# A change to a kernel

A Trainium2 kernel in raw Bass. Each change is traced through the code before it is run; then its result is given, and at the end why.

## The inputs

From the reference program:

~~~python
D_MODEL = 1024
BATCH = 1
SEQ = 1024
DEPTH = 1
DEC_BATCH = 8
DEC_SEQ = 1
PAST_LEN = 1024
PAGE_SIZE = 128
HEAD_DIM = 64
A_HEADS = 8
A_KV_HEADS = 4
A_GROUP = A_HEADS // A_KV_HEADS
D_ATTN = A_HEADS * HEAD_DIM
IDX_HEADS = 8
IDX_DIM = 64
TOPK_MAX = 256
Q_BLOCK = 128
N_BUCKETS = 32
MAX_DISTANCE = 128
H_HEADS = 8
H_KEY = 64
H_VAL = 64
D_HKEY = H_HEADS * H_KEY
D_HGRN = H_HEADS * H_VAL
HG_CHUNK = 64
D_MIX = D_ATTN + D_HGRN
EPS = 1e-6
SPLIT_WIDTHS = (D_ATTN, A_KV_HEADS * HEAD_DIM, A_KV_HEADS * HEAD_DIM, D_ATTN,
                IDX_HEADS * IDX_DIM, IDX_HEADS, IDX_DIM,
                D_HKEY, D_HKEY, D_HGRN, D_HGRN)
D_IN = sum(SPLIT_WIDTHS)
kernel_name = 'hymba_dsa_hgrn2_step'
F32 = jnp.float32
_drawn_inputs = setup_inputs
def setup_inputs(seed: int = 0) -> dict:
    key = jax.random.key(seed)
    ks = jax.random.split(key, 16)
    n_pages = PAST_LEN // PAGE_SIZE
    n_pool = (DEC_BATCH * n_pages * 5) // 4
    nrm = jax.random.normal
    page_table = jax.random.permutation(ks[0], n_pool)[:DEC_BATCH * n_pages]
    page_table = page_table.reshape(DEC_BATCH, n_pages).astype(jnp.int32)
    return {
        'x_prompt': nrm(ks[1], (BATCH, SEQ, D_MODEL), F32),
        'x_sample': nrm(ks[2], (DEC_BATCH, DEC_SEQ, D_MODEL), F32),
        'cache_k': nrm(ks[3], (DEPTH, n_pool, PAGE_SIZE, A_KV_HEADS, HEAD_DIM), F32),
        'cache_v': nrm(ks[4], (DEPTH, n_pool, PAGE_SIZE, A_KV_HEADS, HEAD_DIM), F32),
        'cache_ik': nrm(ks[5], (DEPTH, n_pool, PAGE_SIZE, IDX_DIM), F32),
        'state_hgrn': 0.5 * nrm(ks[6], (DEPTH, DEC_BATCH, H_HEADS, H_KEY, H_VAL), F32),
        'page_table': page_table,
        'rel_bias': 0.5 * nrm(ks[7], (N_BUCKETS, A_HEADS), F32),
        'ln_g': 1.0 + 0.1 * nrm(ks[8], (DEPTH, D_MODEL), F32),
        'w_in': nrm(ks[9], (DEPTH, D_MODEL, D_IN), F32) * D_MODEL ** -0.5,
        'q_norm_g': 1.0 + 0.1 * nrm(ks[10], (DEPTH, HEAD_DIM), F32),
        'k_norm_g': 1.0 + 0.1 * nrm(ks[11], (DEPTH, HEAD_DIM), F32),
        'hgrn_lb': nrm(ks[12], (DEPTH + 1, D_HKEY), F32),
        'hgrn_norm_g': 1.0 + 0.1 * nrm(ks[13], (DEPTH, H_VAL), F32),
        'w_out': nrm(ks[14], (DEPTH, D_MIX, D_MODEL), F32) * D_MIX ** -0.5,
    }
def setup_inputs(seed=0):
    import zlib
    import numpy as np
    out = dict(_drawn_inputs(seed))
    spreads = {}
    factors = {'rel_bias': 3.125, 'q_norm_g': 8.0}
    for name, (base, spread) in spreads.items():
        noise = np.random.default_rng([zlib.crc32(name.encode()), seed]).standard_normal(out[name].shape)
        drawn = base * np.exp(spread * noise) if base else spread * noise
        out[name] = __import__('jax').numpy.asarray(drawn.astype(out[name].dtype))
    for name, factor in factors.items():
        out[name] = (out[name] * factor).astype(out[name].dtype)
    return out
~~~

## The kernel

This version passes the check below. Parts that the changes do not touch are left out, as marked.

~~~python
import numpy as np
import concourse.bass as bass
from concourse import mybir
from contextlib import ExitStack
F32 = mybir.dt.float32
F32R = mybir.dt.float32r
BF16 = mybir.dt.bfloat16
F16 = mybir.dt.float16
I32 = mybir.dt.int32
ACT = mybir.ActivationFunctionType
ALU = mybir.AluOpType
AX = mybir.AxisListType
P = 128
D = 1024
KC = D // P
# ... lines 16 to 28 left out
EPS = 1e-6
# ... lines 30 to 45 left out
NUO = D // UW
# ... lines 47 to 85 left out
KEYS_ROWS_AT, SAMPLE_AT, SAMPLE_SUM_AT = 5, 22, 23
# ... lines 87 to 114 left out
def hymba_step(nc, x_prompt, x_sample, w_main, w_ix, cache_kt, cache_v, cache_ikt, state, pages,
# ... lines 116 to 118 left out
    with ExitStack() as ctx:
# ... lines 120 to 147 left out
        STAT = sb("x_stats", [4, NT + 1])
# ... lines 149 to 159 left out
        BITI = sb("bit", [ROUNDS], I32)
# ... lines 161 to 166 left out
        SQK = sb("qk_square_sums", [3, NT + 1, 12])
# ... lines 168 to 206 left out
        XB, _e = over(S0, ("x_rows", [6, D], F32))
# ... lines 208 to 225 left out
        JA, _ = over(JK0, ("square_junk", [D], BF16))
# ... lines 227 to 231 left out
        XB2, _ = over(I0 + IH // 2 * (T - 2 * P) * 4, ("x_rows_2", [3, D], F32))
# ... lines 233 to 327 left out
        def inverse_root(eng, link, out, x, tmp, done=None):
            link(eng.tensor_scalar(out.bitcast(I32), x.bitcast(I32), -0.5, 1597463007.0, ALU.mult, ALU.add))
            for n in range(3):
                link(eng.tensor_tensor(tmp, out, out, ALU.mult))
                link(eng.tensor_tensor(tmp, tmp, x, ALU.mult))
                link(eng.tensor_scalar(tmp, tmp, -0.5, 1.5, ALU.mult, ALU.add))
                last = eng.tensor_tensor(out, out, tmp, ALU.mult)
# ... lines 335 to 345 left out
        def split_half(gp, u, h, ks=4):
# ... lines 347 to 352 left out
        def split_w(gp, u, ks=4):
# ... lines 354 to 516 left out
        def gp_tail(gp, link):
            def roots(t):
                x, out, tmp = (t[:, k, :, :].rearrange("p i h -> p (i h)") for k in (0, 1, 2))
                link(gp.tensor_scalar(x, x, 1.0 / HD, EPS, ALU.mult, ALU.add))
                inverse_root(gp, link, out, x, tmp)
# ... lines 522 to 570 left out
            link(gp.tensor_scalar(MN[0:BR, 0:1], MN[0:BR, 0:1], 1.0 / HD, EPS, ALU.mult, ALU.add))
# ... lines 572 to 703 left out
        def dve_rows(dve, link, chain):
            dve.wait_ge(s["job_copied"], JOB0[UNITS.index(("q", 1)) + 1])
            x, out, tmp = (SQK[:, k, :, :].rearrange("p i h -> p (i h)") for k in (0, 1, 2))
            link(dve.tensor_scalar(x, x, 1.0 / HD, EPS, ALU.mult, ALU.add))
            link(dve.tensor_scalar(out.bitcast(I32), x.bitcast(I32), -0.5, 1597463007.0, ALU.mult, ALU.add))
            for n in range(3):
                link(dve.tensor_tensor(tmp, out, out, ALU.mult))
                link(dve.scalar_tensor_tensor(tmp, tmp, -0.5, x, ALU.mult, ALU.mult))
                link(dve.scalar_tensor_tensor(out, tmp, 1.5, out, ALU.add, ALU.mult))
# ... lines 713 to 1017 left out
                transposes(m)
                for side in SIDE.get(m, ()):
                    sample(*side)
            values(NA - 2)
            values(NA - 1)
            for y in range(IN_LOOP, len(OUTS)):
                out(y)
                if y == IN_LOOP + 1:
                    mix(NT)
        @block.sync
        def _(sp):
            def load_x(g):
                for i in range(3 * g, 3 * g + 3):
                    sp.dma_start(x_buf(i)[0:rows(i)], x_rows(i)).then_inc(s[f"x_in{i}"], 16)
            load_x(0)
            sp.dma_start(IDN[:, :], c_ident).then_inc(s["ident_in"], 16)
            load_weights(sp, 0)
            sp.dma_start(LG[:, :], bass.AP(ln_g.tensor, 0, [[1, P], [P, KC]]), allow_slow_non_contiguous=True).then_inc(s["gain_in"], 16)
            load_x(1)
            load_x(2)
            load_weights(sp, 1)
            for hh in range(2):
                sp.dma_start(PGX[hh * HD:(hh + 1) * HD, :].rearrange("p (a g) -> p a g", g=NPG),
                             bass.AP(pages.tensor, hh * NPG, [[0, HD], [2 * NPG, SB // 2], [1, NPG]])).then_inc(s["page_rows_in"], 16)
            for dst, src in ((PT_[0:1, :], pages), (LBR[:, :, :], lbs), (BITF[:, :], c_bits),
                             (QG[:, :], q_g), (KG[:, :], k_g), (HNG[:, :], hn_g),
                             (E8[0:8, :], c_e8[0]), (E8H[0:8, :], c_e8[1]), (OH[0:32, :], c_oh), (REL[0:32, :], rel),
                             (INM[:, :, :], c_masks[:, 0:256]),
                             (HM[0:BR, :], c_masks[0:BR, 656:674]), (TRF[:, :], c_masks[:, 400:528]), (ANT[:, :], c_masks[:, 528:656])):
                sp.dma_start(dst, src).then_inc(s["const_in"], 16)
            load_weights(sp, 2)
            load_weights(sp, 3)
            sp.wait_ge(s["index_rows_copied"], 3)
            sp.dma_start(ik_prompt[0, 0].rearrange("(t p) d -> p t d", p=P), IKN[:, 0:NT, :])\
                .then_inc(s["early_outputs_stored"], 16)
            sp.dma_start(ik_sample[0, :, 0, :], IKN[0:SB, NT, :]).then_inc(s["early_outputs_stored"], 16)
            sp.wait_ge(s["bias_table_copied"], 1)
            sp.dma_start(d_ut.ap(), UT[0:AH, :]).then_inc(s["bias_table_out"], 16)
            load_weights(sp, 4)
            staged = 0
            for u in range(3, NU):
                kind, a = UNITS[u]
                late = LATE if u - 2 in HGU and u < LAST else -1
                if u + 2 < NU and late < 0:
                    load_weights(sp, u + 2)
                for q, (v, form, i, c) in enumerate(jobs(u)):
                    n = JOB0[u] + q
                    kind, a = UNITS[v]
                    if q == late and u + 2 < NU:
                        load_weights(sp, u + 2)
                    if u == LAST:
                        sp_last_unit(sp, q)
                    if n == ROWS_AT:
                        load_rows(sp, 0)
                        load_rows(sp, 1)
                    if kind in STAGED:
                        ge(sp, s["job_copied"], n + 1)
                        dst = {"gh": d_gh, "ga": d_ga, "q": d_q, "k": d_k}.get(kind)
                        if kind == "v":
                            dst = v_prompt[0, 0, i * P:(i + 1) * P].rearrange("t h d -> t (h d)") if i < NT \
                                else v_sample[0, :, 0].rearrange("t h d -> t (h d)")
                        else:
                            dst = dst[row0(i):row0(i) + rows(i), a * UW:(a + 1) * UW]
                        sp.dma_start(dst, STG[0:rows(i), staged % 4, :]).then_inc(s[f"rows_out{staged % 4}"], 16)
                        staged += 1
                if kind == "hv":
                    ge(sp, s["job_copied"], JOB0[u + 1])
                    for hh in range(2):
                        src = HV[0:SB, NT, a * UW:(a + 1) * UW].rearrange("b (j h v) -> b h j v", h=2, v=HD)
                        sp.dma_start(d_hv.ap()[hh, :, 2 * a:2 * a + 2, :], src[:, hh]).then_inc(s["hv_out"], 16)
                if u - 3 in HGU[:NG - 1]:
                    j = HGU.index(u - 3)
                    ge(sp, s["chunk_output_copied"], NT * (j + 1))
                    sp.dma_start(d_ho[0:T, j * P:(j + 1) * P].rearrange("(c s) n -> s c n", s=P), HO[:, :, :])\
                        .then_inc(s["ho_out"], 16)
            sp_tail(sp)
        @block.gpsimd
        def _(gp):
            chain = [0]
            def link(ins):
# ... lines 1098 to 1103 stand in the diff
            gp.memset(RM[:, 0:T:P], 0.0).then_inc(s["init_gp"], 1)
            def prep(j):
                gp.wait_ge(s["decay_sums_ready"], j + 1)
                ge(gp, s["chunk_output_ready"], NT * j)
                ge(gp, s["state_updated"], NT * j)
                b4 = FB[:, :].rearrange("p (n t) -> p n t", t=SUB)
                ref = b4[:, :, SUB // 2 - 1]
                ge(gp, s["ho_out"], 16 * j)
                gp.tensor_tensor(QD[:, :].rearrange("p (n t) -> p n t", t=SUB), b4, bc(ref, SUB), ALU.subtract)
                b8 = FB[:, :].rearrange("p (c t) -> p c t", t=P)
                o = 0
                for i in range(NSUB):
                    w = SUB * (i + 1)
                    gp.tensor_tensor(KT[:, o:o + NT * w].rearrange("p (c t) -> p c t", t=w),
                                     bc(ref[:, i:NT * NSUB:NSUB], w), b8[:, :, 0:w], ALU.subtract)
                    o += NT * w
                gp.tensor_tensor(DE[:, 1, :], b8[:, :, P - 1], ref[:, NSUB - 1:NT * NSUB:NSUB], ALU.subtract)
                gp.tensor_scalar(DE[:, 0, :], b8[:, :, P - 1], 1.0, 0.0, ALU.mult, ALU.add).then_inc(s["exponents_ready"], 1)
                gp.wait_ge(s["exponentials_ready"], 3 * j + 1)
                gp.tensor_tensor(QD[:, :], QD[:, :], QB[:, :], ALU.mult).then_inc(s["q_decayed_ready"], 1)
                gp.wait_ge(s["exponentials_ready"], 3 * j + 2)
                k8 = HK[:, :].rearrange("p (c t) -> p c t", t=P)
                o = 0
                for i in range(NSUB):
                    w = SUB * (i + 1)
                    kt = KT[:, o:o + NT * w].rearrange("p (c t) -> p c t", t=w)
                    last = gp.tensor_tensor(kt, kt, k8[:, :, 0:w], ALU.mult)
                    o += NT * w
                last.then_inc(s["k_decayed_ready"], 1)
                if HGU[j] + 3 < NU:
                    split_w(gp, HGU[j] + 3)
                gp.wait_ge(s["exponentials_ready"], 3 * j + 3)
                gp.tensor_tensor(QI[:, :], QI[:, :], QB[:, :], ALU.mult).then_inc(s["prep_done"], 1)
            def chunk(kind, j, c):
                n = NT * j + c
                if kind == "intra":
                    gp.wait_ge(s["intra_copied"], n + 1)
                    gp.tensor_tensor(ATB[:, n % 2], ATB[:, n % 2], INM[:, :, :], ALU.mult).then_inc(s["intra_masked"], 1)
                elif kind == "out":
                    gp.wait_ge(s["chunk_output_ready"], n + 1)
                    gp.wait_ge(s["state_part_decayed"], n + 1)
                    link(gp.tensor_scalar(ST[:, j, :], ST[:, j, :], DE[:, 0, c:c + 1], 0.0, ALU.mult, ALU.add))
                    gp.tensor_tensor(ST[:, j, :], ST[:, j, :], TMP[:, n % 2, :], ALU.add).then_inc(s["state_updated"], 1)
            def load_index_keys(bp):
                if bp == 3:
                    gp.wait_ge(s["x_transposed"], 2 * KC)
                for g in range(NPG):
                    ge(gp, s[f"index_pages_in{bp}"], 16 * g)
                    dst = IKT2[:, g * P:(g + 1) * P] if bp == 3 else IKT[:, bp, g * P:(g + 1) * P]
                    col = bp * NPG + g
                    gp.indirect_dma_start(dst, None, cache_ikt.rearrange("a d k -> (a d) k"),
                                          bass.IndirectOffsetOnAxis(ap=PGX[:, col:col + 1], axis=0))\
                        .then_inc(s[f"index_pages_in{bp}"], 16)
# ... lines 1157 to 1162 stand in the diff
            link(gp.tensor_scalar(PGX[:, :], PGX[:, :], float(HD), 0.0, ALU.mult, ALU.add))
            link(gp.tensor_tensor(PGX[:, :], PGX[:, :], ROWN[:, :], ALU.add))
            load_index_keys(0)
            gp.wait_ge(s["const_in"], CONSTS_IN)
            gp.tensor_scalar(ANR[:, :], ANT[:, :], 1.0, 0.0, ALU.mult, ALU.add)
            gp.tensor_scalar(E8B[0:8, :], E8[0:8, :], 1.0, 0.0, ALU.mult, ALU.add)
            gp.tensor_scalar(TRI[:, P:2 * P], TRF[:, :], 1.0, 0.0, ALU.mult, ALU.add)
            split_w(gp, 2)
            load_index_keys(1)
            split_w(gp, 3)
            load_index_keys(2)
            load_index_keys(3)
            for u in range(2, NU):
                if u > 2 and u + 1 < NU and u not in HGU[1:] and u - 2 not in HGU:
                    split_w(gp, u + 1)
                if u == 3:
                    for t in range(2, NT):
                        gp.wait_ge(s["index_scores_added"], 24 + 4 * (t - 1))
                        diag = SC[:, SC0[t] + P * t:SC0[t] + P * (t + 1)]
                        gp.affine_select(out=diag, in_=diag, compare_op=ALU.is_ge, fill=UNSEEN, base=0,
                                         pattern=[[-1, P]], channel_multiplier=1).then_inc(s["index_scores_causal"], 1)
                if u == 4:
                    gp.wait_ge(s["sample_index_ready"], 1)
                    gp.wait_ge(s["index_products_ready"], len(ITEMS))
                    gp.wait_ge(s["bias_table_ready"], 1)
                    gp.wait_ge(s["early_outputs_stored"], 32)
                    gp.memset(ATB[:, :, :, :], 0.0)
                    gp.memset(QT[:, :, :], 0.0)
                    gp.memset(TMP[:, :, :], 0.0)
                    gp.memset(ST[:, :, :], 0.0).then_inc(s["init_gp"], 1)
                    gp.wait_ge(s["init_gp"], 4)
                if u - 1 in HGU:
                    prep(HGU.index(u - 1))
                for n in range(JOB0[u], JOB0[u + 1]):
                    for event in EVENTS.get(n, ()):
                        chunk(*event)
                    if u in HGU[1:] and n - JOB0[u] in (1, 3):
                        split_half(gp, u + 1, (n - JOB0[u]) // 2)
            gp_tail(gp, link)
        @block.scalar
        def _(act):
            chain = [0]
            def link(ins):
                chain[0] += 1
                ins.then_inc(s["act_chain"], 1)
                act.wait_ge(s["act_chain"], chain[0])
            def squares(i):
                r = rows(i)
                act.wait_ge(s[f"x_in{i}"], 16)
                ge(act, s["x_squares_ready"], i)
                act.activation(JA[0:r, :], x_buf(i)[0:r], ACT.Square,
                               accum_out=STAT[0:r, 0, i:i + 1]).then_inc(s["x_squares_ready"], 1)
            def high_x(c, ks):
                t0, cw = CHUNKS[c]
                for k in ks:
                    act.wait_ge(s["x_transposed"], KC * c + k + 1)
                    act.activation(XH[:, k, t0:t0 + cw], ps(4 + k % 4, cw), ACT.Copy, scale=LG[:, k:k + 1])\
                        .then_inc(s["x_high_ready"], 1)
            def high_w(u):
                w = width(u)
                if u == 2:
                    act.wait_ge(s["job_done"], IX_JOBS)
                elif NU > u > 2:
                    act.wait_ge(s["job_done"], JOB0[u - 1])
                elif u == NU:
                    act.wait_ge(s["sample_values_done"], SB)
                elif u == NU + 1:
                    act.wait_ge(s["sample_values_done"], SB)
                    act.wait_ge(s["sample_attn_out"], 16 * KVH)
                elif u > NU + 1:
                    act.wait_ge(s["out_done"], OEND[u - NU - 2])
                for h in range(2):
                    act.wait_ge(s[f"weights_in{h}"], 16 * (u + 1))
                    act.activation(WH[:, u % 2, 4 * h:4 * h + 4, 0:w], WR[:, h, :, 0:w], ACT.Copy)\
                        .then_inc(s["weights_high_ready"], 1)
            def prep_log(j):
                act.wait_ge(s["job_copied"], JOB0[HGU[j] + 1])
                c = slice(j, j + 1)
                act.activation(KSS[:, j, :], FS[:, j, :], ACT.Identity, scale=NOML[:, c], bias=OML[:, c])
                act.activation(FS[:, j, :], FS[:, j, :], ACT.Identity, scale=OML[:, c], bias=LB[:, c])
# ... lines 1243 to 1311 left out
                elif kind == "ix":
                    t0, cw = CHUNKS[c]
                    hi = min(T - t0, cw)
                    act.activation(IXT[0:XW, t0:t0 + cw], ps(bank, cw, XW), ACT.Copy)
                    act.activation(IA[0:HD, t0:t0 + hi], ps(bank, hi, HD), ACT.Copy)
                    last = act.activation(IB[HD:P, t0:t0 + hi], ps(bank, hi, HD), ACT.Copy)
                elif kind == "hg":
                    t0, cw = CHUNKS[c]
                    hi = min(T - t0, cw)
                    dst, samp, fn = ((FB, FS, ACT.Sigmoid), (QB, QSS, ACT.Silu))[i]
                    if q == 0 and a > 0:
                        act.wait_ge(s["prep_done"], a)
                    if q == 0 and a == 0:
                        act.wait_ge(s["index_scores_added"], len(ITEMS))
                    last = act.activation(dst[:, t0:t0 + hi], ps(bank, hi), fn)
                    if c == 2:
                        last = act.activation(samp[:, a, :], ps(bank, SB, o=hi), fn)
                elif kind == "hv":
                    last = act.activation(HV[0:r, i, a * UW:(a + 1) * UW], ps(bank, UW, r), ACT.Copy)
                elif kind in STAGED:
                    g = staged[0]
                    ge(act, s[f"rows_out{g % 4}"], 16 * (g // 4))
                    last = act.activation(STG[0:r, g % 4, :], ps(bank, UW, r),
                                          ACT.Silu if kind in ("gh", "ga") else ACT.Copy)
                    if kind in ("q", "k"):
                        h0 = AH if kind == "k" else a * 4
                        for h in range(4):
                            last = act.activation(ps(bank, HD, r, o=UW + h * HD), ps(bank, HD, r, o=h * HD), ACT.Square,
                                                  accum_out=SQK[0:r, 0, i, h0 + h:h0 + h + 1])
                    staged[0] += 1
                last.then_inc(s["job_copied"], 1)
            def index_rows():
                act.wait_ge(s["job_copied"], IX_JOBS)
                act.activation(IKNEW[0:HD, :], IXT[0:HD, T:TT:2], ACT.Copy)
                act.activation(IKNEW[HD:P, :], IXT[0:HD, T + 1:TT:2], ACT.Copy).then_inc(s["new_index_keys_ready"], 1)
                for g, (lo, hi) in enumerate(((0, 5), (5, NT), (NT, NT + 1))):
                    act.wait_ge(s["index_rows_transposed"], min(g, 1) + 1)
                    r = rows(lo)
                    src = ps(6 + min(g, 1), 512, r)[:, (lo - 5 * min(g, 1)) * XW:(hi - 5 * min(g, 1)) * XW]\
                        .rearrange("p (i n) -> p i n", n=XW)
                    act.activation(IW[0:r, lo:hi, :], src[:, :, HD:XW], ACT.Copy, scale=float(IH ** -0.5 * HD ** -0.5))
                    act.activation(IKN[0:r, lo:hi, :], src[:, :, 0:HD], ACT.Copy).then_inc(s["index_rows_copied"], 1)
                act.wait_ge(s["bias_table_ready"], 1)
                act.activation(UT[0:AH, :], ps(4, UL, AH), ACT.Copy, scale=8.0).then_inc(s["bias_table_copied"], 1)
            def index_relu(m):
                t, h = ITEMS[m]
                w = P * (t + 1)
                act.wait_ge(s["index_products_ready"], m + 1)
                ge(act, s["index_scores_added"], m - 1)
                act.activation(RB[:, m % 2, 0:w], ps(4 + 2 * (m % 2), w), ACT.Relu).then_inc(s["index_relu_ready"], 1)
            def lower_bounds():
                act.wait_ge(s["init_dve"], 2)
                link(act.activation(LB[:, :], OML[:, :], ACT.Sigmoid))
                link(act.activation(OML[:, :], OML[:, :], ACT.Sigmoid, scale=-1.0))
                link(act.activation(NOML[:, :], OML[:, :], ACT.Copy, scale=-1.0))
            act.wait_ge(s["init_dve"], 1)
            act.activation(RI[:, 0:1], CNT[:, 0:1], ACT.Square)
            for i in range(3):
                squares(i)
            high_w(0)
            for i in range(3, 6):
                squares(i)
            act.wait_ge(s["gain_in"], 16)
            high_x(0, range(KC))
            high_w(1)
            for i in range(6, NT + 1):
                squares(i)
            for u in (0, *range(2, NU)):
                if 1 < u < NU - 1:
                    high_w(u + 1)
                if u == HGU[0]:
                    lower_bounds()
                for q in range(len(jobs(u))):
                    n = JOB0[u] + q
                    evac(u, q)
                    if n < 4:
                        high_x(1 + n // 2, range(4 * (n % 2), 4 * (n % 2) + 4))
                    if n == 4:
                        high_w(2)
                    if n == KEYS_ROWS_AT:
# ... lines 1392 to 1398 stand in the diff
                    if u - 1 in HGU and q == 1:
                        prep_log(HGU.index(u - 1))
                    if u - 1 in HGU and q == 6:
                        prep_exp(HGU.index(u - 1), 0)
                    if u - 1 in HGU and q == 7:
                        prep_exp(HGU.index(u - 1), 1)
                        prep_exp(HGU.index(u - 1), 2)
                    if u - 1 in HGU and q == NT:
                        prep_heads(HGU.index(u - 1))
                    for event in EVENTS.get(n, ()):
                        chunk(*event)
                    if n == BIAS_AT:
                        act_bias(act)
                    if n in BUILD_AT:
                        act_query_tile(act, BUILD_AT[n])
                        if n == JOB0[NU] - 1:
                            act.activation(RI[:, 0:1], IDN[:, 0:1], ACT.Exp)
                    if n == QUERIES_AT:
                        act_sample_queries(act)
            act_tail(act, link, high_w)
        @block.vector
        def _(dve):
            chain = [0]
            def link(ins):
                chain[0] += 1
                ins.then_inc(s["dve_chain"], 1)
                dve.wait_ge(s["dve_chain"], chain[0])
            dve.memset(STAT[:, 0, :], 1.0)
            dve.memset(SQK[:, 0, :, :], 1.0)
            dve.memset(CNT[:, :], 0.0)
            dve.memset(TRI[:, 0:P], 0.0)
            dve.memset(U[:, :], 0).then_inc(s["init_dve"], 1)
            dve.wait_ge(s["init_dve"], 1)
            def x_roots(g):
                c = slice(3 * g, 3 * g + 3)
                dve.wait_ge(s["x_squares_ready"], 3 * g + 3)
                x, y, tmp = STAT[:, 1, c], STAT[:, 3, c], STAT[:, 2, c]
                link(dve.tensor_scalar(x, STAT[:, 0, c], 1.0 / D, EPS, ALU.mult, ALU.add))
                link(dve.tensor_scalar(y.bitcast(I32), x.bitcast(I32), -0.5, 1597463007.0, ALU.mult, ALU.add))
                for n in range(3):
                    link(dve.tensor_tensor(tmp, y, y, ALU.mult))
                    link(dve.scalar_tensor_tensor(tmp, tmp, -0.5, x, ALU.mult, ALU.mult))
                    link(dve.scalar_tensor_tensor(y, tmp, 1.5, y, ALU.add, ALU.mult))
            def x_scale(g):
                if g == 2:
                    dve.wait_ge(s["x_transposed"], KC)
                for i in range(3 * g, 3 * g + 3):
                    r = rows(i)
                    dve.tensor_scalar(XD[0:r, g % 2, i % 3, 0:r], IDN[0:r, 0:r], STAT[0:r, 3, i:i + 1], None, ALU.mult)\
                        .then_inc(s["x_scale_ready"], 1)
            def low_x(c, ks):
                t0, cw = CHUNKS[c]
                for k in ks:
                    dve.wait_ge(s["x_high_ready"], KC * c + k + 1)
                    dve.scalar_tensor_tensor(XL[:, k, t0:t0 + cw], ps(4 + k % 4, cw), LG[:, k:k + 1],
                                             f(XH[:, k, t0:t0 + cw]), ALU.mult, ALU.subtract).then_inc(s["x_low_ready"], 1)
            def constants():
                dve.wait_ge(s["const_in"], CONSTS_IN)
                dve.tensor_copy(BITI[:, :], BITF[:, :])
                dve.tensor_tensor(OML[:, :], LBR[:, 0, :], LBR[:, 1, :], ALU.subtract).then_inc(s["init_dve"], 1)
            def low_index(n, u, i, c):
                t0, cw = CHUNKS[c]
                dve.wait_ge(s["job_copied"], n + 1)
                if u == UIX:
                    hi = min(T - t0, cw)
                    for stack in (IB[0:HD, t0:t0 + hi], IA[HD:P, t0:t0 + hi]):
                        last = dve.tensor_tensor(stack, ps(BANK[n], hi, HD), f(IA[0:HD, t0:t0 + hi]), ALU.subtract)
                else:
                    lo, hi = max(2 * P - t0, 0), min(T - t0, cw)
                    j = 2 * UNITS[u][1] + i
                    dst = slice(t0 + lo - 2 * P, t0 + hi - 2 * P)
                    dve.tensor_tensor(IQS[HD:P, 2 * j, dst], ps(BANK[n], hi - lo, HD, o=lo), f(IQS[0:HD, 2 * j, dst]),
                                      ALU.subtract)
                    last = dve.tensor_tensor(IQS[0:HD, 2 * j + 1, dst], ps(BANK[n], hi - lo, P, HD, lo),
                                             f(IQS[HD:P, 2 * j + 1, dst]), ALU.subtract)
                last.then_inc(s["index_low_ready"], 1)
            def add_scores(m):
                t, h = ITEMS[m]
                w = P * (t + 1)
                sc = SC[:, SC0[t]:SC0[t] + w]
                dve.wait_ge(s["index_relu_ready"], m + 1)
                if h == 0:
                    ins = dve.tensor_scalar(sc, RB[:, m % 2, 0:w], IW[:, t, h:h + 1], None, ALU.mult)
                else:
                    dve.wait_ge(s["index_scores_added"], m)
                    ins = dve.scalar_tensor_tensor(sc, RB[:, m % 2, 0:w], IW[:, t, h:h + 1], sc, ALU.mult, ALU.add)
                ins.then_inc(s["index_scores_added"], 1)
            def index_weights():
                dve.wait_ge(s["index_weights_spread"], 1)
                dve.wait_ge(s["const_in"], CONSTS_IN)
                link(dve.tensor_tensor(HMT[0:BR, :], ps(7, IH, BR), HM[0:BR, 0:8], ALU.mult))
                link(dve.reduce_sum(IWC[0:BR, :], HMT[0:BR, :], axis=AX.X))
                dve.tensor_scalar(WSEL[0:BR, :], HM[0:BR, 8:16], IWC[0:BR, 0:1], None, ALU.mult)\
                    .then_inc(s["index_weights_selected"], 1)
            def sample_rounds(a, b):
                for n in range(a, b):
                    sample_round(dve, link, n, JK[0:SB, 0:PAST + 1])
            def sample_scores():
                dve.wait_ge(s["sample_index_summed"], 1)
                dve.tensor_copy(SCS[0:SB, 0:PAST + 1], ps(4, PAST + 1, SB)).then_inc(s["sample_index_ready"], 1)
            def search():
                dve.wait_ge(s["index_scores_causal"], 6)
                count(lambda k: 0.0, ALU.is_ge, chain[0])
                chain[0] += 6
                link(dve.tensor_scalar(XM[:, 0:6], CNT[:, 0:6], float(TOPK), -1.0, ALU.is_lt, ALU.mult))
            tiles = [(t - 2, SC[:, SC0[t]:SC0[t] + P * (t + 1)], P * (t + 1)) for t in range(2, NT)]
            def count(threshold, op, done):
                for k, sc, w in tiles:
                    dve.tensor_scalar(JK[:, 0:w], sc, threshold(k), None, op, ALU.add,
                                      accum_out=CNT[:, k:k + 1]).then_inc(s["dve_chain"], 1)
                    dve.wait_ge(s["dve_chain"], done + k + 1)
            def rounds(a, b):
                start = chain[0]
                with dve.Fori(a, b) as it:
                    done = (it - a) * 9 + start
                    dve.scalar_tensor_tensor(CAND[:, 0:6], U[:, 0:6], BITI[:, bass.ds(it, 1)], XM[:, 0:6],
                                             ALU.bitwise_or, ALU.bitwise_xor).then_inc(s["dve_chain"], 1)
                    dve.wait_ge(s["dve_chain"], done + 1)
                    count(lambda k: CAND[:, k:k + 1].bitcast(F32), ALU.is_ge, done + 1)
                    dve.tensor_scalar(HIT[:, 0:6], CNT[:, 0:6], float(TOPK), BITF[:, bass.ds(it, 1)],
                                      ALU.is_ge, ALU.mult).then_inc(s["dve_chain"], 1)
                    dve.wait_ge(s["dve_chain"], done + 8)
                    dve.tensor_tensor(U[:, 0:6], U[:, 0:6], HIT[:, 0:6], ALU.bitwise_or).then_inc(s["dve_chain"], 1)
                    dve.wait_ge(s["dve_chain"], done + 9)
                chain[0] = start + 9 * (b - a)
            def scan(j):
                dve.wait_ge(s["decay_logs_ready"], j + 1)
                dve.tensor_tensor_scan(FB[:, :], RM[:, :], FB[:, :], 0.0, ALU.mult, ALU.add)\
                    .then_inc(s["decay_sums_ready"], 1)
            def masks():
                link(dve.tensor_tensor(CAND[:, 0:6], U[:, 0:6], XM[:, 0:6], ALU.bitwise_xor))
                count(lambda k: CAND[:, k:k + 1].bitcast(F32), ALU.is_gt, chain[0])
                chain[0] += 6
                link(dve.tensor_scalar(NEED[:, 0:6], CNT[:, 0:6], -1.0, float(TOPK), ALU.mult, ALU.add))
                for k, sc, w in tiles:
# ... lines 1534 to 1540 stand in the diff
            dve.wait_ge(s["gain_in"], 16)
            low_x(0, range(KC))
            x_roots(2)
            x_scale(2)
            for u in (0, 2, 3):
                for q, (v, form, i, c) in enumerate(jobs(u)):
                    n = JOB0[u] + q
                    if n < LOWS:
                        low_index(n, v, i, c)
                    if n < 4:
                        low_x(1 + n // 2, range(4 * (n % 2), 4 * (n % 2) + 4))
                    if n == JOB0[2]:
                        constants()
                    for m in ITEMS_AT.get(n, ()):
                        if m == 0:
                            index_weights()
                        add_scores(m)
            search()
            rounds(0, 6)
            sample_scores()
            rounds(6, 7)
            scan(0)
            rounds(7, 18)
            scan(1)
            rounds(18, 28)
            dve.wait_ge(s["sample_index_ready"], 1)
            sample_rounds(0, 2)
            scan(2)
            rounds(28, ROUNDS)
            masks()
            dve_rows(dve, link, chain)
            sample_rounds(2, 5)
            dve_norm(dve, link, chain, 0)
            scan(3)
            dve_norm(dve, link, chain, 1)
            sample_rounds(5, 20)
            dve_builds(dve, link, chain)
            dve_tail(dve, link)
        @block.tensor
        def _(pe):
            def transpose_x(c, ks):
                t0, cw = CHUNKS[c]
                pe.wait_ge(s["x_scale_ready"], 3 * c + 3)
                for k in ks:
                    ge(pe, s["x_low_ready"], KC * c + k - 3)
                    for i in range(3 * c, 3 * c + 3):
                        r = rows(i)
                        last = pe.matmul(ps(4 + k % 4, r, o=row0(i) - t0), x_buf(i)[0:r, k * P:(k + 1) * P],
                                         XD[0:r, c % 2, i % 3, 0:r], start=True, stop=True)
                    last.then_inc(s["x_transposed"], 1)
            def chunk(kind, j, c):
                n = NT * j + c
                bank = 6 + n % 2
                v = HV[:, c, j * P:(j + 1) * P]
                if kind == "intra":
                    if c == 0:
                        pe.wait_ge(s["k_decayed_ready"], j + 1)
                        pe.wait_ge(s["q_by_head_ready"], j + 1)
                    ge(pe, s["intra_copied"], n - 1)
                    o = 0
                    for i in range(NSUB):
                        w = SUB * (i + 1)
                        pe.matmul(ps(bank, 2 * SUB, w, o=2 * SUB * i), KT[:, o + c * w:o + (c + 1) * w],
                                  QT[:, :, c * P + i * SUB:c * P + (i + 1) * SUB], start=True, stop=True)
                        o += NT * w
                    o -= NT * P
                    pe.transpose(ps(bank, P, o=256), KT[:, o + c * P:o + (c + 1) * P], IDN[:, :]).then_inc(s["intra_products_ready"], 1)
                elif kind == "keys":
                    pe.wait_ge(s["intra_copied"], n + 1)
                    ge(pe, s["state_part_decayed"], n)
                    pe.matmul(ps(5, P), KTN[:, n % 2, :], v, start=True, stop=True).then_inc(s["state_part_ready"], 1)
                else:
                    ge(pe, s["state_updated"], n)
                    ge(pe, s["chunk_output_copied"], n)
                    if n == 0:
                        pe.wait_ge(s["init_gp"], 4)
                    if c == 0:
                        pe.wait_ge(s["prep_done"], j + 1)
                    pe.matmul(ps(4, P), QI[:, c * P:(c + 1) * P], ST[:, j, :], start=True, stop=False)
                    pe.wait_ge(s["intra_masked"], n + 1)
# ... lines 1621 to 1667 left out
            def unit(group):
                begun = set()
                for q, (u, form, i, c) in enumerate(jobs(group)):
# ... lines 1671 to 1704 left out
                    if n == SAMPLE_AT:
                        sample_index()
                    if n == SAMPLE_SUM_AT:
# ... lines 1708 to 1718 left out
_OUTS = [(1, T, D), (SB, 1, D), (1, 1, T, KVH, HD), (1, 1, T, KVH, HD), (1, 1, T, HD), (1, 1, HH, HD, HD),
# ... lines 1720 to 1761 left out
def kernel(**inputs):
# ... lines 1763 to 1772 left out
    data = {
# ... lines 1774 to 1781 left out
        "ln_g": np.broadcast_to(x["ln_g"][0], (P, D)),
# ... lines 1783 to 1798 left out
~~~

## The check

Each version is built for the chip and then run in the instruction-level simulator with its race detector on. The run must end, and the outputs must be finite and agree with the reference within bounds. A version can fail by a data race, a semaphore race, a deadlock, NaN or inf, wrong values, a read of memory that it has not written, or a refusal by the build. The simulator fills memory that was never written with NaN and refuses most reads of bytes that still belong to an earlier tile. The race detector takes semaphore waits and drains, with what follows from them, as order. Queue order serves between TensorE's matmuls and transposes, except in the row-tile case below; on another engine it does not order a compute instruction's write after an earlier compute instruction's read, whatever the distance. It also counts as data races, when nothing orders them, two engines on one PSUM bank and 32-partition quadrant, reads included; two matmuls from different row tiles of one tiling mode into one bank and quadrant; and two Pool instructions in which different Q7 cores both read or both write the same 16 partitions, the cores being counted from each operand's start partition. A wait on an engine's compute instruction covers its earlier compute instructions. Most reads of SBUF or PSUM bytes last written under another tensor's name are refused, padding included.

## Change 1, to the kernel above

~~~diff
--- before.py
+++ after.py
@@ -1098,6 +1098,15 @@
                 chain[0] += 1
                 ins.then_inc(s["gp_chain"], 1)
                 gp.wait_ge(s["gp_chain"], chain[0])
+            def first_roots():
+                x, y, tmp = STAT[:, 1, 0:3], STAT[:, 3, 0:3], STAT[:, 2, 0:3]
+                gp.wait_ge(s["x_squares_ready"], 3)
+                link(gp.tensor_scalar(x, STAT[:, 0, 0:3], 1.0 / D, EPS, ALU.mult, ALU.add))
+                link(gp.tensor_scalar(y, x, -0.5, 1.0, ALU.pow, ALU.mult))
+                link(gp.tensor_tensor(tmp, y, y, ALU.mult))
+                link(gp.tensor_tensor(tmp, tmp, x, ALU.mult))
+                link(gp.tensor_scalar(tmp, tmp, -0.5, 1.5, ALU.mult, ALU.add))
+                gp.tensor_tensor(y, y, tmp, ALU.mult).then_inc(s["first_roots_ready"], 1)
             gp.memset(IQP[:, :, :], 0.0).then_inc(s["init_gp"], 1)
             gp.memset(RM[:, :], 1.0).then_inc(s["init_gp"], 1)
             gp.wait_ge(s["init_gp"], 2)
@@ -1157,6 +1166,7 @@
             gp.wait_ge(s["init_gp"], 3)
             for hh in range(2):
                 link(gp.iota(ROWN[hh * HD:(hh + 1) * HD, :], [[0, SB // 2 * NPG]], base=0, channel_multiplier=1))
+            first_roots()
             split_w(gp, 0)
             split_w(gp, 1)
             gp.wait_ge(s["page_rows_in"], 32)
@@ -1392,7 +1402,7 @@
                         index_rows()
                     for m in ITEMS_AT.get(n, ()):
                         index_relu(m)
-                    if n == SAMPLE_SUM_AT:
+                    if n == SAMPLE_AT:
                         act.wait_ge(s["early_outputs_stored"], 32)
                         act.wait_ge(s["sample_index_done"], 4)
                         act.activation(RSM[0:BR, :], ps(4, PAST + 1, BR), ACT.Relu).then_inc(s["sample_index_relu"], 1)
@@ -1534,7 +1544,7 @@
                     dve_mask(dve, link, k, P, sc, w, JK, CU, MSK[:, SC0[k + 2]:SC0[k + 2] + w])
                     dve.wait_ge(s["masks_ready"], k + 1)
             dve.wait_ge(s["ident_in"], 16)
-            x_roots(0)
+            dve.wait_ge(s["first_roots_ready"], 1)
             x_scale(0)
             x_roots(1)
             x_scale(1)
~~~

### Trace

1. Hunks in order.
 - Hunk 1 defines `first_roots()` on the Pool queue. It touches `STAT` rows 0 to 3, columns 0:3, waits on `x_squares_ready`, links through `gp_chain`, and increments a new name, `first_roots_ready`.
 - Hunk 2 calls it after the two linked `gp.iota` and before `split_w(gp, 0)`.
 - Hunk 3 moves the ACT block that writes `RSM` from `ps(4, PAST + 1, BR)` from job 23 (`SAMPLE_SUM_AT`) to job 22 (`SAMPLE_AT`).
 - Hunk 4 replaces `x_roots(0)` on VectorE by `dve.wait_ge(s["first_roots_ready"], 1)`.

2. Who writes the first operand? `STAT[:, 0, 0:3]` is set by `dve.memset(STAT[:, 0, :], 1.0)` and then by three `accum_out=STAT[0:r, 0, i:i + 1]` on ACT. ACT starts with `act.wait_ge(s["init_dve"], 1)`, which sits on DVE's last memset and covers the earlier ones. Each square increments `x_squares_ready`, and square i waits for the count i, so 3 means columns 0, 1 and 2 are done. The Pool waits for 3, and the memset follows from that through ACT. Tiles 0 to 2 have all 128 rows, so no row is unset.

3. Inside `first_roots`: row 1 is written from row 0, row 3 from row 1, row 2 from row 3, row 2 from rows 2 and 1, row 2 in place, then row 3 from rows 3 and 2. The first five are linked, each waiting for its own count in `gp_chain`. The sixth reads row 2 after the fifth's wait and increments `first_roots_ready`. No read meets an unwritten byte: rows 1, 2 and 3 are each written before use. All operands start at partition 0, so Pool core k keeps its partitions 16k to 16k+15.

4. Values. x = sum/1024 + EPS. `y` is `(x pow -0.5) * 1.0`, then tmp = y·y·x, tmp = 1.5 − 0.5·tmp, y = y·tmp. That is one Newton step for x^(-1/2). If x = 1.0, y = 1, tmp = 1 and y stays 1. A seed off by a relative e leaves about 1.5e². The removed code did three steps from the bit seed, so the result is at least comparable if pow is accurate. The mean of 1024 squares is near 1, strictly positive, so there is no NaN from a negative base.

5. Is the operand legal? The output is SBUF, the scalars are immediates, and nothing is in PSUM, which the Trainium skill's GPSIMD page forbids to Pool. The kernel already uses two-op `gp.tensor_scalar` forms with immediates. Whether `ALU.pow` is accepted on Pool is not settled by the printed lines, and the Trainium skill does not say. This stays a residual risk of a build refusal.

6. The semaphore name. `s["first_roots_ready"]` has no printed creation, and the lines that build `s` are left out. If the dictionary came from a fixed list, the build would stop on the missing key. The diff adds nothing to such a list, and the printed lines do not show which it is. This is a second residual risk, not a finding.

7. Could the new Pool wait close a cycle? The Pool reaches it after `init_gp` ≥ 3 (its own memsets) and two linked iotas. It needs ACT's first three squares, which need `x_in0..2` from `load_x(0)`, the first DMAs on the SP queue, and `init_dve` 1. None of these waits for Pool. ACT runs `high_w(0)` only afterwards, and `split_w(gp, 0)` follows on Pool. DVE waits for `ident_in` and then for the Pool, and nothing the Pool needs comes later on DVE. The chain is ACT squares, Pool roots, DVE `x_scale(0)`, PE transposes: acyclic.

8. Does the removed `x_roots(0)` carry a needed wait? It held `dve.wait_ge(s["x_squares_ready"], 3)`. That order now reaches DVE through the Pool's wait. `x_scale(0)` reads `STAT[0:r, 3, i:i + 1]` for i = 0, 1, 2 and `IDN` after `ident_in`. The increment on the sixth Pool instruction covers row 3. `x_roots(1)` uses columns 3:6 and `x_roots(2)` columns 6:9, which are other bytes. ACT's later squares write row 0, columns 3 and up. No pair overlaps unordered.

9. The chain counts. `x_roots(0)` made 2 + 3·3 = 11 links on DVE. Later uses take `chain[0]` at trace time: `rounds` uses `start = chain[0]`, and `count` takes `chain[0]` as `done`. Dropping 11 increments and 11 counts together keeps them equal. On Pool, five links are added to both the Python count and the semaphore, so later `link` waits are raised by five. The unlinked sixth increments a different semaphore and disturbs neither.

10. Contention on the last Pool instruction: the next Pool work is `split_w(gp, 0)`, whose body is left out; the printed uses concern weights, not `STAT`. No later printed Pool instruction touches `STAT`, so its missing link is not needed on Pool.

11. Hunk 3, job 22 on ACT. Order there: `evac(u, q)`, the rows test (22 is not 5), the `index_relu(m)` of job 22, then the waits for `early_outputs_stored` ≥ 32 and `sample_index_done` ≥ 4. The stores need `index_rows_copied` ≥ 3, which ACT made at job 5 by `index_rows()`, and SP issues both before job-dependent work. So 32 arrives without anything from ACT after job 22.

12. Can `sample_index_done` reach 4? PE has `if n == SAMPLE_AT: sample_index()`, with the test at job 22. ACT's evacuation and relus of job 22 precede its wait, so anything PE needs from ACT up to job 22 is already issued. A deadlock would need `sample_index` to wait for ACT work of job 23. PE enters it before job 23's turn, and the passing ACT order did job 23's `evac` ahead of this block merely by position. The body of `sample_index` is left out, so this is not closed by print; its call at 22 makes a dependence on job 23 unlikely.

13. Data order of the moved block. It reads PSUM from bank 4 on (1025 columns, three banks) and writes `RSM`. The wait on `sample_index_done` orders the read after PE's matmuls; it was the same guard before. Would an item of job 23 reuse those banks between? Then PE would need a guard against the sample scores in the passing version too, and an earlier read only frees the banks sooner. At job 23 PE's `SAMPLE_SUM_AT` work comes with or after this block's single `sample_index_relu` increment, and its count is unchanged.

14. Could `RSM` lie over bytes that only job 23's evacuation released? What step 13 loses is the wait of job 23 on PE's matmuls. The explicit `early_outputs_stored` wait is kept. The placement of `RSM` is left out; no printed line gives it another tenant alive through job 23.

15. Weighing. No fault follows from the printed lines. The residual risks, in order met, are the build's acceptance of `ALU.pow` on Pool and of the new semaphore name, then an unseen dependence of `sample_index` on job 23. The riskiest new access is DVE's read of `STAT[0:r, 3, i:i + 1]` written by Pool, closed by `dve.wait_ge(s["first_roots_ready"], 1)`. The forecast is a pass.

Verdict before the run: it passes the check (chance of passing: 66 in 100).

### Result

The version was refused by the build.

~~~text
AssertionError: tensor_scalar on nc.gpsimd: op0=pow and op1=mult must each be one of bypass, add, subtract, mult, max, min, is_equal, is_gt, is_ge, is_le, is_lt, the Pool engine's TENSOR_SCALAR op set (neuron-cc: NCC_IXCG966 "Instruction engine check failed (Pool)"; a bit-vector op pair is a Vector-engine-only form there, NCC_IBIR766). not_equal and the bit-vector ops run on nc.vector.tensor_scalar; divide, pow, mod and abs_max on neither engine's tensor_scalar
  line 1806, in kernel: hymba_step(nc, *args)
  line 1094, in hymba_step: @block.gpsimd
  line 1169, in _: first_roots()
  line 1105, in first_roots: link(gp.tensor_scalar(y, x, -0.5, 1.0, ALU.pow, ALU.mult))
~~~

## Trying a fix

Step 5 left open whether Pool accepts `ALU.pow`. The message settles it: op0=pow is outside Pool's TENSOR_SCALAR set, at line 1105. VectorE refuses it too, so the seed must be the mult/add bit form of `inverse_root`, which needs its three Newton steps.

~~~diff
--- before.py
+++ after.py
@@ -1103,9 +1103,13 @@
                 gp.wait_ge(s["x_squares_ready"], 3)
                 link(gp.tensor_scalar(x, STAT[:, 0, 0:3], 1.0 / D, EPS, ALU.mult, ALU.add))
-                link(gp.tensor_scalar(y, x, -0.5, 1.0, ALU.pow, ALU.mult))
-                link(gp.tensor_tensor(tmp, y, y, ALU.mult))
-                link(gp.tensor_tensor(tmp, tmp, x, ALU.mult))
-                link(gp.tensor_scalar(tmp, tmp, -0.5, 1.5, ALU.mult, ALU.add))
-                gp.tensor_tensor(y, y, tmp, ALU.mult).then_inc(s["first_roots_ready"], 1)
+                link(gp.tensor_scalar(y.bitcast(I32), x.bitcast(I32), -0.5, 1597463007.0, ALU.mult, ALU.add))
+                for n in range(3):
+                    link(gp.tensor_tensor(tmp, y, y, ALU.mult))
+                    link(gp.tensor_tensor(tmp, tmp, x, ALU.mult))
+                    link(gp.tensor_scalar(tmp, tmp, -0.5, 1.5, ALU.mult, ALU.add))
+                    last = gp.tensor_tensor(y, y, tmp, ALU.mult)
+                    if n < 2:
+                        link(last)
+                last.then_inc(s["first_roots_ready"], 1)
             gp.memset(IQP[:, :, :], 0.0).then_inc(s["init_gp"], 1)
             gp.memset(RM[:, :], 1.0).then_inc(s["init_gp"], 1)
~~~

Pool now uses only mult and add, as `inverse_root(gp, link, out, x, tmp)` already does there, and three steps refine the seed. The helper makes 13 links instead of five, and Python count and semaphore rise together; the last product alone signals VectorE. The build stopped before it met the name `first_roots_ready`, and the ACT block moved to job 22 is still unproved. Those hidden risks outweigh that of the arithmetic, but a pass is likelier. Chance of passing: 70 in 100.

The patched version passed the check.

The run confirms the mult/add seed, the name `first_roots_ready` and the earlier `RSM` block on the simulator; the patched version was not run on a chip. It cures the fault and keeps the roots on Pool, their signal to VectorE and the moved `RSM` block; only the one-step pow form is given up. Two wordings need correcting: "must be" and "needs" are too strong, since the message rules out pow but does not prescribe the bit seed or three Newton steps, which are the kernel's own form on both engines; and "Pool now uses only mult and add" holds in `first_roots` alone, as `prep` has `ALU.subtract`.

## Why change 1 failed

The deciding rule comes from the build's message: both ops of a Pool `tensor_scalar` have to belong to that engine's accepted set. Before the change the printed Pool `tensor_scalar` lines kept to it, with mult and add alone: `x_roots(0)` formed these roots on VectorE from mult and add on the bits viewed as I32, and `gp_tail` runs `inverse_root` on Pool with the same two ops in its `tensor_scalar` lines. The printed lines of the passing code never use pow.

On a chip. The build refuses this version, so no program exists and nothing reaches a chip.

The trace in hindsight. Step 5 met the deciding op and rightly left it open, as a residual risk of a build refusal. The two-op immediate forms that it cited are no evidence for pow, since those printed for Pool use only mult and add. The printed code held a strong hint: `inverse_root`, run on Pool by `gp_tail`, and `x_roots` on VectorE both spend a bit-level seed and three Newton steps on a reciprocal root. The step that went wrong is step 15, which listed this risk, named DVE's read of `STAT` as the riskiest new access and forecast a pass; the refusal should have outranked the pass. Step 4 judged the accuracy on the condition that pow is accurate.

Step 6's doubt about the name `first_roots_ready` was not borne out: the patched version uses the name on Pool and on VectorE, and it built and passed. Steps 12 to 14 left the moved `RSM` block partly open; the patched version keeps that move and passed, so it was no fault under this check.

To carry over. When a change moves arithmetic to Pool or brings in an ALU op that the printed kernel does not use there, check each op of a `tensor_scalar` against that engine's accepted set; pow is accepted by neither Pool's nor VectorE's. A kernel that builds a root from a bit seed and Newton steps is a reason to doubt a one-instruction shortcut.
